# A change to a kernel

A Trainium2 kernel in Tile. Each change is traced through the code before it is run; then its result is given, and at the end why.

## The inputs

From the reference program:

~~~python
D_MODEL = 1024
BATCH = 1
SEQ = 2048
DEPTH = 1
MIX_W = D_MODEL
POOL_W = MIX_W // 2
POOL_GROUPS = 4
POOL_GC = POOL_W // POOL_GROUPS
POOL_WINDOWS = (2, 4, 8, 16)
RWKV_C = MIX_W - POOL_W
HEAD_N = 64
N_HEAD = RWKV_C // HEAD_N
DECAY_LORA = 64
ICLR_LORA = 64
GATE_LORA = 128
SHIFT_COLS = 3 * RWKV_C + DECAY_LORA + ICLR_LORA + GATE_LORA
IN_COLS = POOL_W + SHIFT_COLS
D_FF = ((8 * D_MODEL // 3 + 255) // 256) * 256
RMS_EPS = 1e-6
GN_EPS = 64e-5
kernel_name = "hybrid_pool_rwkv7_adaln_block"
_drawn_inputs = setup_inputs
def setup_inputs(seed: int = 0) -> dict:
    key = jax.random.key(seed)
    ks = iter(jax.random.split(key, 32))
    f32 = jnp.float32
    nrm = lambda shape, s: jax.random.normal(next(ks), shape, f32) * s
    uni = lambda shape, lo, hi: jax.random.uniform(next(ks), shape, f32, lo, hi)
    L, D, C = DEPTH, D_MODEL, RWKV_C
    return {
        "x": nrm((BATCH, SEQ, D), 1.0),
        "c": nrm((BATCH, D), 1.0),
        "ada_w": nrm((L, D, 6 * D), D ** -0.5),
        "ada_b": nrm((L, 6 * D), 0.02),
        "norm1_g": 1.0 + nrm((L, D), 0.02),
        "w_in": nrm((L, D, IN_COLS), D ** -0.5),
        "mu_shift": uni((L, SHIFT_COLS), 0.05, 0.95),
        "pool_w": nrm((L, POOL_GROUPS, POOL_GC, POOL_GC), POOL_GC ** -0.5),
        "pool_scale": 1.0 + nrm((L, POOL_W), 0.1),
        "w0": uni((L, C), -6.0, -1.0),
        "w_decay_up": nrm((L, DECAY_LORA, C), 0.5 * DECAY_LORA ** -0.5),
        "a0": nrm((L, C), 0.1),
        "w_iclr_up": nrm((L, ICLR_LORA, C), 0.5 * ICLR_LORA ** -0.5),
        "w_gate_up": nrm((L, GATE_LORA, C), GATE_LORA ** -0.5),
        "k_k": 0.85 + nrm((L, C), 0.02),
        "k_a": 1.0 + nrm((L, C), 0.02),
        "r_k": nrm((L, C), 0.1),
        "lnx_w": 1.0 + nrm((L, C), 0.02),
        "lnx_b": nrm((L, C), 0.02),
        "w_out": nrm((L, MIX_W, D), MIX_W ** -0.5),
        "norm2_g": 1.0 + nrm((L, D), 0.02),
        "w_ffn_gu": nrm((L, D, 2 * D_FF), D ** -0.5),
        "w_ffn_down": nrm((L, D_FF, D), D_FF ** -0.5),
        "final_g": 1.0 + nrm((D,), 0.02),
    }
def setup_inputs(seed=0):
    import zlib
    import numpy as np
    out = dict(_drawn_inputs(seed))
    spreads = {}
    factors = {'norm1_g': 4.846,
     'w_decay_up': 10.176,
     'a0': 5.698,
     'k_a': 3.525,
     'lnx_w': 200.0,
     'lnx_b': 200.0,
     'norm2_g': 20.513,
     'final_g': 24.374,
     'pool_scale': 6.029,
     'k_k': 64.0}
    for name, (base, spread) in spreads.items():
        noise = np.random.default_rng([zlib.crc32(name.encode()), seed]).standard_normal(out[name].shape)
        drawn = base * np.exp(spread * noise) if base else spread * noise
        out[name] = __import__('jax').numpy.asarray(drawn.astype(out[name].dtype))
    for name, factor in factors.items():
        out[name] = (out[name] * factor).astype(out[name].dtype)
    return out
~~~

## The kernel

This version passes the check below. Parts that the changes do not touch are left out, as marked.

~~~python
import math
import concourse.bass as bass
import concourse.tile as tile
from concourse import mybir
F32 = mybir.dt.float32
F32R = mybir.dt.float32r
AF = mybir.ActivationFunctionType
ALU = mybir.AluOpType
PSUM = bass.MemoryType.PSUM
DRAM = bass.MemoryType.DRAM
D = 1024
T = 2048
KT = D // 128
TB = 512
NB = T // TB
CH = 64
NC = TB // CH
FT = 22
NZ = 18
WINS = (2, 4, 8, 16)
DEC = -0.5 * math.exp(-0.5)
COLS = {}
_o = 0
for _n, _w in (
    ("c", 8), ("n1", 8), ("n2", 8), ("fg", 8), ("ab", 48), ("mu", 14), ("ps", 4), ("w0", 4), ("a0", 4),
    ("kk", 4), ("ka", 4), ("rk", 4), ("lw", 4), ("lb", 4),
):
    COLS[_n] = (_o, _w)
    _o += _w
NCOLS = _o
CONSTS = {}
_o = 0
for _n, _w in (("id", 128), ("gm", 128), ("sm", 512), ("ic", 64)):
    CONSTS[_n] = (_o, _w)
    _o += _w
NCONST = _o
# ... lines 37 to 49 stand in the diff
    nc = tc.nc
    V, S, G, P, Q = nc.vector, nc.scalar, nc.gpsimd, nc.tensor, nc.sync
    dram = tc.alloc_tile_pool(name="dram", bufs=1, space=DRAM)
    keep = tc.alloc_tile_pool(name="keep", bufs=1)
    wp = tc.alloc_tile_pool(name="wp", bufs=1)
    col = keep.tile([128, NCOLS], F32, name="col")
    Q.dma_start(col, io["cols"])
    cst = keep.tile([128, NCONST], F32, name="cst")
    Q.dma_start(cst, io["consts"])
    def C(n):
        o, w = CONSTS[n]
        return cst[:, o : o + w]
    def K(n, i=None):
        o, w = COLS[n]
        return col[:, o : o + w] if i is None else col[:, o + i : o + i + 1]
    ident = C("id")
    one1 = keep.tile([128, 1], F32, name="one1")
    G.memset(one1, 1.0)
    sums = keep.tile([128, 3, 128], F32R, name="sums")
    raw = wp.tile([128, 8, 128], F32, tag="w", bufs=6, name="sums0")
    Q.dma_start(raw[:, 0:2, :], io["sums"])
    S.copy(sums[:, 0:2, :], raw[:, 0:2, :])
    S.activation(sums[:, 2, :], ident, AF.Identity, bias=1.0, scale=0.0)
    bd, cmat = sums[:, 0, :], sums[:, 1, :]
    ones = sums[:, 2, :].bitcast(F32)
    sel = keep.tile([128, 4, 40], F32R, name="sel")
    Q.dma_start(raw[:, 6:8, :], io["sel"])
    S.copy(sel.rearrange("p a h -> p (a h)"), raw[:, 6:8, :].rearrange("p a b -> p (a b)")[:, 0:160])
    selT = keep.tile([128, 4, 128], F32R, name="selT")
    Q.dma_start(raw[:, 2:6, :], io["selT"])
    S.copy(selT, raw[:, 2:6, :])
# ... lines 81 to 87 left out
    dPM = [dram.tile([128, 4, TB], F32, name=f"dPM{b}") for b in range(NB)]
    dX2 = [dram.tile([128, KT, TB], F32, name=f"dX2{b}") for b in range(NB)]
    pcs = keep.tile([128, NB * NC, 4], F32, name="pcs")
    dWI = [dram.tile([2, 128, 8, 128], F32, name=f"dWI{ct}") for ct in range(NZ)]
    def wload(src, n=8):
        raw = wp.tile([128, 8, 128], F32, tag="w", bufs=6, name="wraw")
        Q.dma_start(raw[:, :n, :], src)
        return raw
    def wpair():
        return (wp.tile([128, 8, 128], F32R, tag="w", bufs=6, name=name) for name in ("whi", "wlo"))
    def wsplit(raw, n=8, keep_in=None):
        hi, lo = wpair()
        S.copy(hi[:, :n, :], raw[:, :n, :])
        V.tensor_tensor(lo[:, :n, :], raw[:, :n, :], hi[:, :n, :].bitcast(F32), op=ALU.subtract)
        if keep_in is not None:
            for i, t in enumerate((hi, lo)):
                Q.dma_start(keep_in[i], t.bitcast(F32))
        return hi, lo
    def wsplit_kept(kept):
        hi, lo = wpair()
        for i, t in enumerate((hi, lo)):
            Q.dma_start(t.bitcast(F32), kept[i])
        return hi, lo
    def weights():
        srcs = []
        for b in range(NB):
            pool, first, then = [0, 1, 2, 3], [16, 17, 8, 9, 10, 11], [q + ct for ct in range(4) for q in (4, 12)]
# ... lines 115 to 129 stand in the diff
            with tc.high_priority(offset=100 if n_done > 1 else 2):
                ahead = make()
            if cur:
                yield cur
        yield ahead
    def split_one(src, n, of):
        if of and of[1]:
            return wsplit_kept(dWI[of[0]])
        return wsplit(wload(src, n), n, dWI[of[0]] if of else None)
    def strassen_parts(f):
        own = {}
        def split_pair(src, n):
            hi, lo = (four(F32R, "gw") if n == 2 else two(F32R, [128, 1, 4, 128], "gw") for _ in range(2))
            S.copy(hi, src)
            V.tensor_tensor(lo, src, hi.bitcast(F32), op=ALU.subtract)
            return hi, lo
        def halves(raw):
            return raw.rearrange("p (h k) m -> p h k m", h=2)
        def gate():
            own["g"], own["u"] = halves(wload(io["w_gu"][f])), halves(wload(io["w_gu"][FT + f]))
            return split_pair(own["g"], 2)
        def pair():
            return halves(wp.tile([128, 8, 128], F32, tag="w", bufs=6, name="ws"))
# ... lines 153 to 178 stand in the diff
    def parts(pool, tag, src, bufs, n=TB, eng=None):
        hi = pool.tile([128, n], F32R, tag=tag, name="hi", bufs=bufs)
        lo = pool.tile([128, n], F32R, tag=tag, name="lo", bufs=bufs)
        S.copy(hi, src)
        (eng or V).tensor_tensor(lo, src, hi.bitcast(F32), op=ALU.subtract)
        return hi, lo
    def zero_rows(hl):
        S.activation(hl, C("sm")[:, 0 : hl.shape[1]], AF.Copy, scale=0.0)
    def stack(hl, src):
        S.copy(hl, src)
        V.tensor_tensor(hl[0:8], src[0:8], hl[0:8].bitcast(F32), op=ALU.subtract)
    eps = keep.tile([128, 2], F32, name="eps")
    G.memset(eps[:, 0:1], 1e-6)
    G.memset(eps[:, 1:2], 64e-5)
    cact = keep.tile([128, 8], F32, name="cact")
    th8 = keep.tile([128, 8], F32, name="th8")
    S.activation(th8, K("c"), AF.Tanh, scale=0.5)
    V.scalar_tensor_tensor(th8, th8, 1.0, K("c"), op0=ALU.add, op1=ALU.mult)
    V.tensor_scalar(cact, th8, 0.5, None, op0=ALU.mult)
    omm = keep.tile([128, 14], F32, name="omm")
    V.tensor_scalar(omm, K("mu"), -1.0, 1.0, op0=ALU.mult, op1=ALU.add)
    halves = keep.tile([128, 16], F32, name="halves")
    w0h, a0h, kah, kao = (halves[:, 4 * i : 4 * i + 4] for i in range(4))
    V.tensor_scalar(w0h, K("w0"), 0.5, None, op0=ALU.mult)
    V.tensor_scalar(a0h, K("a0"), 0.5, None, op0=ALU.mult)
    V.tensor_scalar(kah, K("ka"), 0.5, None, op0=ALU.mult)
    V.tensor_scalar(kao, K("ka"), -0.5, 1.0, op0=ALU.mult, op1=ALU.add)
    mod = keep.tile([128, 48], F32, name="mod")
    gs = keep.tile([128, 16], F32, name="gs")
    G1, G2 = gs[:, 0:8], gs[:, 8:16]
    def ada_steps(acc, psum, ptag, pbufs, j, tile_of):
        for k in range(KT):
            w = tile_of(k)
            if k == 0:
                V.tensor_scalar(acc, w, cact[:, k : k + 1], None, op0=ALU.mult)
            else:
                V.scalar_tensor_tensor(acc, w, cact[:, k : k + 1], acc, op0=ALU.mult, op1=ALU.add)
            yield
        ps = psum.tile([128, TB], F32, tag=ptag, name="ada", bufs=pbufs)
        for m in range(8):
            P.matmul(ps[:, m : m + 1], acc[:, m * 128 : m * 128 + 128], one1, start=True, stop=True)
        V.tensor_tensor(mod[:, 8 * j : 8 * j + 8], ps[:, 0:8], K("ab")[:, 8 * j : 8 * j + 8], op=ALU.add)
    def rms_scale(pool, psum, ptag, pbufs, xs, last=False):
        acc = pool.tile([128, TB], F32, tag="rs", name="acc", bufs=1)
        sums = [acc]
        for k in range(KT):
            if k == 0:
                S.square(acc, xs[k])
            else:
                sq = pool.tile([128, TB], F32, tag="nt", name="sq", bufs=2)
                S.square(sq, xs[k])
                if last and k == KT - 1:
                    sums.append(sq)
                else:
                    G.tensor_tensor(acc, acc, sq, op=ALU.add)
        ps = lambda: psum.tile([128, TB], F32, tag=ptag, name="ms", bufs=pbufs)
        r4, ps = rms_column(sums, ps()), ps()
        rms_spread(r4, ps, None if last else acc)
        return ps if last else acc
    def rms_column(sums, ps):
        for j in range(4):
            for i, s in enumerate(sums):
                P.matmul(ps[:, j : j + 1], s[:, 128 * j : 128 * j + 128], one1, start=i == 0, stop=i + 1 == len(sums))
        r4 = keep.tile([128, 4], F32, tag="r4", name="r4", bufs=7)
        S.activation(r4, ps[:, 0:4], AF.Sqrt, bias=eps[:, 0:1], scale=1.0 / D)
        V.reciprocal(r4, r4)
        return r4
    def rms_spread(r4, ps, rs):
        for j in range(4):
            P.matmul(ps[:, 128 * j : 128 * j + 128], r4[:, j : j + 1].to_broadcast([128, 128]), ident, start=True, stop=True)
        if rs is not None:
            S.copy(rs, ps)
    def norm(xs, rs, gain):
        for k in range(KT):
            V.scalar_tensor_tensor(xs[k], xs[k], gain[:, k : k + 1], rs, op0=ALU.mult, op1=ALU.mult)
    def split(xs, shift, hh, hl):
        with tc.high_priority(offset=400):
            for k in range(KT):
                sh = shift[:, k : k + 1]
                S.activation(hh[k], xs[k], AF.Identity, bias=sh)
                V.scalar_tensor_tensor(hl[k], xs[k], sh, hh[k].bitcast(F32), op0=ALU.add, op1=ALU.subtract)
    def invert(pool, N, e):
        W = pool.tile([128, 32, 32], F32, tag="W", name="W", bufs=1)
        G.memset(W, 0.0)
        G.memset(W.rearrange("p a b -> p (a b)")[:, 0:1024:33], 1.0)
        for t in range(31, 0, -1):
# ... lines 265 to 273 left out
            e.tensor_tensor(W[:, 0:t, t:32], W[:, 0:t, t:32], tv, op=ALU.add)
        return W
    pe0 = tc.alloc_tile_pool(name="pe0", bufs=1, reuse_waits="tile")
    p0 = tc.alloc_tile_pool(name="p0", bufs=1, reuse_waits="tile")
    r0 = tc.alloc_tile_pool(name="r0", bufs=1, side="right", reuse_waits="tile")
    ps0 = tc.alloc_tile_pool(name="ps0", bufs=1, space=PSUM)
    psr = tc.alloc_tile_pool(name="psr", bufs=1, side="right", space=PSUM)
    turn = [0]
    def load_x(b):
        xs = []
        for k in range(KT):
            xt = pe0.tile([128, TB], F32, tag="xt", name="xt", bufs=8)
            Q.dma_start(xt, io["xT"][k, :, b * TB : (b + 1) * TB])
            xs.append(xt)
        return xs
    def ada_load(j, tags):
        get = []
        for tag in tags:
            bufs = {"zk": 4, "tmp": 4, "hh": KT, "hl": KT}.get(tag)
            if bufs:
                pool = p0 if bufs == 4 else r0
                get += [[pool.tile([128, 512], F32, tag=tag, name="adaw", bufs=bufs) for _ in range(4)] for _ in range(bufs // 4)]
# ... lines 296 to 299 left out
        for h in range(2):
            for k in range(KT):
                Q.dma_start(get[h][k], io["ada"][j, k][:, 4 * h : 4 * h + 4, :].rearrange("p a b -> p (a b)"))
        return get
    def ada_first(j, get):
        acc = pe0.tile([128, 1024], F32, tag="W", name="aacc", bufs=1)
        for h in range(2):
            a = acc[:, 512 * h : 512 * h + 512]
            ps = ps0.tile([128, TB], F32, tag="lo", name="ada", bufs=2)
            for m in range(4):
                P.matmul(ps[:, m : m + 1], get[h][0][:, m * 128 : m * 128 + 128], cact[:, 0:1], start=True, stop=True)
            for k in range(1, KT):
# ... lines 312 to 314 left out
                else:
                    V.scalar_tensor_tensor(a, t, cact[:, k : k + 1], a, op0=ALU.mult, op1=ALU.add)
            for m in range(4, 8):
                P.matmul(ps[:, m : m + 1], a[:, m * 128 - 512 : m * 128 - 384], one1, start=True, stop=True)
            c = slice(8 * j + 4 * h, 8 * j + 4 * h + 4)
            V.tensor_tensor(mod[:, c], ps[:, 0:4], K("ab")[:, c], op=ALU.add)
            V.tensor_tensor(mod[:, c], ps[:, 4:8], mod[:, c], op=ALU.add)
            if j == 1:
                g = slice(4 * h, 4 * h + 4)
                V.scalar_tensor_tensor(G1[:, g], mod[:, c], 1.0, K("n1")[:, g], op0=ALU.add, op1=ALU.mult)
# ... lines 325 to 327 left out
    rs = rms_scale(pe0, ps0, "lo", 2, xs)
    norm(xs, rs, G1)
    with tc.high_priority(offset=30):
        ada_first(0, shift1)
    def ada_rest():
        acc = pe0.tile([128, 1024], F32, tag="W", name="aacc", bufs=1)
        yield from ada_steps(acc, ps0, "lo", 2, 2, lambda k: wload(io["ada"][2, k]).rearrange("p a b -> p (a b)"))
    def ada_parts(j, acc_tile, w_tile, psum, n):
        for h in range(8 // n):
            acc = acc_tile()
            for k in range(KT):
                w = w_tile()
                Q.dma_start(w, io["ada"][j, k][:, n * h : n * h + n, :].rearrange("p a b -> p (a b)"))
                if k == 0:
                    V.tensor_scalar(acc, w, cact[:, k : k + 1], None, op0=ALU.mult)
                else:
                    V.scalar_tensor_tensor(acc, w, cact[:, k : k + 1], acc, op0=ALU.mult, op1=ALU.add)
                yield
            ps = psum()
            for m in range(n):
                P.matmul(ps[:, m : m + 1], acc[:, m * 128 : m * 128 + 128], one1, start=True, stop=True)
            c = slice(8 * j + n * h, 8 * j + n * h + n)
            V.tensor_tensor(mod[:, c], ps[:, 0:n], K("ab")[:, c], op=ALU.add)
    def ada_second():
        for j in (4, 3):
            yield from ada_parts(
                j,
                lambda: box["qn"].tile([128, 256], F32, tag="aacc", name="aacc", bufs=1),
                lambda: box["qn"].tile([128, 256], F32, tag="adaw", name="adaw", bufs=2),
                lambda: psr.tile([128, TB], F32, tag="mm", name="ada", bufs=2),
                2,
            )
        V.scalar_tensor_tensor(G2, mod[:, 32:40], 1.0, K("n2"), op0=ALU.add, op1=ALU.mult)
    rest = ada_rest()
    zv = p0.tile([128, 4, 64], F32, tag="tmp", name="zv", bufs=4)
    G.memset(zv, 0.0)
    Q.dma_start(dV[:, :, 0:64], zv)
    carry = [p0.tile([128, 16], F32, name=f"carry{i}") for i in range(2)]
    halo = [r0.tile([128, 4, 16], F32, name=f"halo{i}") for i in range(2)]
    G.memset(carry[0], 0.0)
    G.memset(halo[0], 0.0)
# ... lines 369 to 371 left out
    for b in range(NB):
        hh, hl = ([r0.tile([128, TB], F32R, tag=tag, name=tag, bufs=KT) for _ in range(KT)] for tag in ("hh", "hl"))
        split(xs, mod[:, 0:8], hh, hl)
        def project(ct, b=b):
            w = next(stream)
# ... lines 377 to 388 left out
        def shifted(ct, tag, bufs=1):
            j = ct - 4
            ps = project(ct)
            t1 = tmp_tile("t1")
# ... lines 393 to 400 left out
        def pool_out(g, b=b):
            pm = psr.tile([128, TB], F32, tag="mm", name="pm", bufs=2)
# ... lines 403 to 437 left out
        S.activation(xg, xg, AF.Tanh, scale=0.5)
        V.tensor_scalar(xg, xg, 0.5, 0.5, op0=ALU.mult, op1=ALU.add)
# ... lines 440 to 452 left out
        for ct in range(4):
            zk = shifted(8 + ct, "zk", 4)
            sq = tmp_tile("sqk")
# ... lines 456 to 465 left out
        if b + 1 < NB:
            xs = load_x(b + 1)
            rs = rms_scale(pe0, ps0, "lo", 2, xs)
# ... lines 469 to 473 left out
        N = p0.tile([128, 32, 32], F32, name="N")
        for ct in range(4):
# ... lines 476 to 507 left out
            P.matmul(pn, selT[:, ct, :], nkp, start=True, stop=True)
            V.scalar_tensor_tensor(kn, zk, K("kk", ct), pn, op0=ALU.mult, op1=ALU.mult)
# ... lines 510 to 515 left out
            Q.dma_start(dAR[b][:, :, ct, :].rearrange("c p t -> p c t"), ar2)
            q = p0.tile([128, TB], F32, name="q")
            S.activation(q, tha, AF.Identity, bias=kao[:, ct : ct + 1], scale=kah[:, ct : ct + 1])
            V.tensor_tensor(q, q, zk, op=ALU.mult)
            V.scalar_tensor_tensor(kn, tha, 1.0, kn, op0=ALU.add, op1=ALU.mult)
# ... lines 521 to 524 left out
            G.tensor_tensor(bh, bk2, pp[:, :, CH : CH + 1].to_broadcast([128, NC, 128]), op=ALU.mult)
            Q.dma_start(dBH[b][:, :, ct, :].rearrange("c p t -> p c t"), bh)
            V.scalar_tensor_tensor(q, zr, K("rk", ct), q, op0=ALU.mult, op1=ALU.mult)
            bonus = parts(p0, "hl2", q, 2, eng=G)
            if ct % 2 == 0:
                gm = p0.tile([128, 2, NC, 2, 128], F32, name="gm")
            for hf in range(2):
                ps = [ps0.tile([128, 4, 128], F32, tag="gr", name="gr", bufs=2) for _ in range(2)]
                with tc.high_priority(offset=100):
                    for c in range(4):
                        for par in range(2):
                            r = slice(64 * par, 64 * par + 64)
                            turned = P.matmul(
                                ps[par][:, c, :], bk2[r, 4 * hf + c, :], ar2[r, 4 * hf + c, :], start=True, stop=True
                            )
                if hf == 0:
                    pb = small_psum("pb")
                    with tc.issue_after(turned.ins):
# ... lines 543 to 545 left out
                    Q.dma_start(dBV[b][:, ct, :], bv)
                for par in range(2):
                    V.tensor_tensor(gm[:, ct % 2, 4 * hf : 4 * hf + 4, par, :], ps[par], gmask, op=ALU.mult)
            Q.dma_start(
                dGM[b][:, :, ct].rearrange("c p a t -> p c (a t)"), gm[:, ct % 2].rearrange("p c a t -> p c (a t)")
            )
            if ct % 2 == 1:
                g5 = gm.rearrange("p x c a t -> p (x c a) t")
                for bi in range(2):
                    q0 = 64 * bi + 32 * (ct // 2)
                    r = slice(32 * bi, 32 * bi + 32)
                    last = V.transpose(N[q0 : q0 + 32, :, :], g5[r, :, r].rearrange("p u t -> p t u"))
        if b == 0:
            Q.dma_start(dN[0], invert(pe0, N, V))
        else:
            Q.dma_start(dN[b], N)
    for _ in rest:
        pass
# ... lines 564 to 573 left out
    G.memset(Sb[0], 0.0)
    G.memset(Sb[1], 0.0)
    for tag, shape, bufs in (("N1", [128, 32, 32], 1), ("W", [128, 32, 32], 1), ("itmp", [128, 256], 1), ("m11", [32, 4, NC, 2, 32], 2)):
        for _ in range(bufs):
            pe1.tile(shape, F32, tag=tag, name=tag, bufs=bufs)
    MT = pe1.tile([128, 4, NC, 2, 64], F32, name="MT", bufs=1)
    for i in range(2):
        G.memset(MT[64 * i + 32 : 64 * i + 64].rearrange("p a c h t -> p (a c h) t")[:, :, 0:32], 0.0)
    def diagonals(b):
        N = pe1.tile([128, 32, 32], F32, tag="N1", name="N1", bufs=1)
        Q.dma_start(N, dN[b])
        W = invert(pe1, N, G) if b else N
        yield
# ... lines 587 to 589 left out
        mm = m11.rearrange("p a c h t -> p (a c h) t")
        for g in range(2):
            us = slice(32 * g, 32 * g + 32)
            for bi in range(2):
# ... lines 594 to 599 left out
                yield
            V.transpose(mm[:, us, :].rearrange("p u j -> p j u"), W[32 * g : 32 * g + 32])
            yield
    def chunk(b, c, m11, yh, yl):
# ... lines 604 to 608 left out
        Q.dma_start(g, dGM[b][c].rearrange("p x a t -> p (x a) t"))
        a = p1.tile([128, 4, 128], F32, tag="car", name="car")
        Q.dma_start(a, dAR[b][c])
        bh = p1.tile([128, 4, 128], F32, tag="cbh", name="cbh")
        Q.dma_start(bh, dBH[b][c])
        v = p1.tile([128, 4, 128], F32, tag="cv", name="cv")
        Q.dma_start(v, dV[:, :, cc * CH : cc * CH + 128])
        qs = p1.tile([128, 8, 32], F32, tag="qs", name="qs")
        ps = ps1.tile([128, 8, 32], F32, tag="gr", name="pq", bufs=1)
        for h in range(8):
            P.matmul(ps[hi, h, :], g[0:32, h, 32:64], m11[:, h // 2, c, h % 2, :], start=True, stop=True)
        S.copy(qs[hi], ps[hi])
        ps = ps1.tile([128, 8, 32], F32, tag="gr", name="pq2", bufs=1)
        for h in range(8):
            P.matmul(ps[lo, h, :], qs[hi, h, :], MT[hi, h // 2, c, h % 2, 32:64], start=True, stop=True)
        S.copy(MT[lo, :, c, :, 32:64], ps[lo].rearrange("p (a h) t -> p a h t", h=2))
        uv = p1.tile([128, 8, 64], F32, tag="uv", name="uv")
        ps = ps1.tile([128, 4, 128], F32, tag="tr", name="trv")
        for pr in range(4):
            P.transpose(ps[:, pr, :], v[:, pr, :], ident)
        S.copy(uv[64:128].rearrange("p h i -> p (h i)"), ps[64:128].rearrange("p a b -> p (a b)"))
        bt = p1.tile([128, 8, 64], F32, tag="bt", name="bt")
        ps = ps1.tile([128, 4, 128], F32, tag="tr", name="trb")
        for pr in range(4):
            P.transpose(ps[:, pr, :], bh[:, pr, :], ident)
        S.copy(bt.rearrange("p h i -> p (h i)"), ps.rearrange("p a b -> p (a b)"))
        pss = p1.tile([128, 4, 64], F32, tag="pss", name="pss")
        for par in range(2):
            r = slice(64 * par, 64 * par + 64)
            G.tensor_tensor(pss[r], sb[r, :, r], pcs[r, cc, :].unsqueeze(2).to_broadcast([64, 4, 64]), op=ALU.mult)
        with tc.high_priority(offset=100):
            px = ps1.tile([128, 8, 64], F32, tag="px", name="px")
            for h in range(8):
                box["first"] = P.matmul(px[o : o + 64, h, :], g[64:128, h, 0:64], uv[64:128, h, :], start=h == 0, stop=False, skip_group_check=True)
            for pr in range(4):
                P.matmul(
# ... lines 645 to 650 left out
            for h in range(8):
                P.matmul(pu[0:64, h, :], mt[:, h // 2, c, h % 2, :], xx[o : o + 64, h, :], start=True, stop=True)
            S.copy(uv[0:64], pu[0:64])
            pn = ps1.tile([128, 4, 64], F32, tag="us", name="pn")
            for h in range(8):
                r = slice(64 * (h % 2), 64 * (h % 2) + 64)
                P.matmul(pn[r, h // 2, :], bt[:, h, :], uv[:, h, :], start=True, stop=True)
            for par in range(2):
                r = slice(64 * par, 64 * par + 64)
                box["add"] = V.tensor_tensor(sn[r, :, r], pn[r], pss[r], op=ALU.add)
        py = ps1.tile([128, 4, 64], F32, tag="py", name="py")
        for pr in range(4):
            P.matmul(py[:, pr, :], sb[:, pr, :], a[:, pr, 64:128], start=pr == 0, stop=False, skip_group_check=True)
        for h in range(8):
            r = slice(64 * (h % 2), 64 * (h % 2) + 64)
            P.matmul(py[r, h // 2, :], uv[:, h, :], g[:, h, 64:128], start=False, stop=h >= 6, skip_group_check=True)
        t = slice(c % 4 * CH, c % 4 * CH + CH)
        S.copy(yh[:, :, t], py)
        V.tensor_tensor(yl[:, :, t], py, yh[:, :, t].bitcast(F32), op=ALU.subtract)
    HB = TB // 2
    def into(hi, lo, t):
        S.copy(hi, t)
        V.tensor_tensor(lo, t, hi.bitcast(F32), op=ALU.subtract)
    def mixer_norm(b, hf, yh, yl, mh, ml):
        cols = slice(hf * HB, hf * HB + HB)
        def all4(name):
            return box["qn"].tile([128, 4, HB], F32, tag=name, name=name, bufs=1)
        bv, gg, ce, sq = all4("bv1"), all4("gg1"), all4("ce1"), all4("sq1")
        Q.dma_start(bv, dBV[b][:, :, cols])
        Q.dma_start(gg, dG[b][:, :, cols])
        for c2 in (slice(0, 2), slice(2, 4)):
# ... lines 682 to 684 left out
            S.square(sq[:, c2, :], pc)
        hi = box["qn"].tile([128, 4, HB], F32R, tag="sqh", name="sqh", bufs=1)
        lo = box["qn"].tile([128, 4, HB], F32R, tag="sql", name="sql", bufs=1)
        into(hi, lo, sq)
        pv = ps1.tile([40, HB], F32, tag="gn", name="pv", bufs=1)
        for ct in range(4):
            P.matmul(pv, sel[:, ct, :], hi[:, ct, :], start=ct == 0, stop=False)
            P.matmul(pv, sel[:, ct, :], lo[:, ct, :], start=False, stop=ct == 3)
        sd = box["qn"].tile([40, HB], F32, tag="sd", name="sd", bufs=1)
        S.activation(sd, pv, AF.Sqrt, bias=eps[0:40, 1:2], scale=1.0 / 64)
        for t in (slice(0, 128), slice(128, 256)):
            V.reciprocal(sd[:, t], sd[:, t])
        stack(sp[0:40], sd)
        for c2 in (0, 2):
            pb = ps1.tile([128, 2, HB], F32, tag="gn", name="pr", bufs=1)
            for ct in (c2, c2 + 1):
                P.matmul(pb[:, ct - c2, :], selT[:, ct, :], sp, start=True, stop=True)
            for ct in (c2, c2 + 1):
                x = ce[:, ct, :]
                V.scalar_tensor_tensor(x, x, K("lw", ct), pb[:, ct - c2, :], op0=ALU.mult, op1=ALU.mult)
# ... lines 705 to 742 stand in the diff
    inv = {}
    second = ada_second()
    with tc.issue_after(last.ins):
        for _ in diagonals(0):
            pass
    for b in range(NB):
        steps = diagonals(b + 1) if b + 1 < NB else iter(())
        for hf in range(2):
            yh = p1y.tile([128, 4, HB], F32R, tag="yh", name="yh")
            yl = p1y.tile([128, 4, HB], F32R, tag="yl", name="yl")
            for c in range(4 * hf, 4 * hf + 4):
                chunk(b, c, inv[b], yh, yl)
                with tc.issue_after(box["add"].ins):
                    for _ in range((1, 0, 0, 2, 2, 2, 0, 0)[c]):
                        next(steps, None)
                if b == 0 and hf == 0:
                    next(last_pool_mixer)
                elif c + 1 < 4 * hf + 4:
                    out_after(b * NC + c)
                if b * NC + c >= 6:
                    with tc.issue_after(box["add"].ins):
                        for _ in range(3):
                            next(second, None)
            if b == 0 and hf == 0:
                next(last_pool_mixer, None)
                r0.release()
                r1 = box["q"] = tc.alloc_tile_pool(name="r1", bufs=1, side="right", reuse_waits="tile")
                r1n = box["qn"] = tc.alloc_tile_pool(name="r1n", bufs=1, side="right", reuse_waits="tile")
# ... lines 771 to 777 stand in the diff
    for _ in second:
        pass
    ps1.release()
    r1n.release()
    p1y.release()
    p1.release()
    pe1.release()
    p2 = box["p2"] = tc.alloc_tile_pool(name="p2", bufs=1, reuse_waits="tile")
    ps2 = tc.alloc_tile_pool(name="ps2", bufs=1, space=PSUM, reuse_waits="tile")
    dA = [dram.tile([2, 128, TB], F32, name=f"dA{f}") for f in range(FT)]
    NAMES = ("b11", "b21", "b22", "t1", "t2", "t3", "t4")
# ... lines 789 to 795 stand in the diff
            r = p2.tile([128, TB], F32, tag="rs", name="rs", bufs=2)
# ... lines 797 to 802 stand in the diff
                x = q[i, j] = temp("x2t")
                kk = k + 4 * i
                Q.dma_start(x, dX2[2 * s + j][:, kk, :])
                V.scalar_tensor_tensor(x, x, G2[:, kk : kk + 1], rs[j], op0=ALU.mult, op1=ALU.mult)
                S.activation(x, x, AF.Identity, bias=mod[:, 24 + kk : 25 + kk])
            row = {}
            def halves_of(n, t):
# ... lines 810 to 829 stand in the diff
                P.matmul(
                    ps, w[e][:, i, k, :], ops[k][name][x], start=start and k == 0 and n == 0, stop=k == 3 and n == 2,
                    skip_group_check=True,
                )
    def gate_up(f, ops):
        a, d, b = psum("ga"), psum("gd"), psum("gb")
        w = next(stream)
        product(a, w, 0, ops, "b11", True)
# ... lines 838 to 850 stand in the diff
        product(d, w, 0, ops, "b22", False)
        V.tensor_tensor(g1, d, g1, op=ALU.add)
        product(a, w, 1, ops, "t3", False)
        V.tensor_tensor(up1, a, up1, op=ALU.add)
        w = next(stream)
        yield
        product(a, w, 0, ops, "t4", False)
        for j, (g, up) in enumerate(((g1, up1), (g0, a))):
            th = temp("th")
            S.activation(th, g, AF.Tanh, scale=0.5)
            V.scalar_tensor_tensor(th, th, 1.0, g, op0=ALU.add, op1=ALU.mult)
            V.scalar_tensor_tensor(th, th, 0.5, up, op0=ALU.mult, op1=ALU.mult)
            Q.dma_start(dA[f][1 - j], th)
    def halves_of_a(s):
        ahead = None
        for b in range(2):
            for f in range(FT):
                cur = ahead
                with tc.high_priority(offset=100):
                    t = two(F32, [128, TB], "ar")
                    Q.dma_start(t, dA[f][b])
                    a = four(F32R, "a").rearrange("p h k m -> p h (k m)")
                    ahead = a[:, 0], a[:, 1]
                    into(*ahead, t)
                if cur:
                    yield cur
# ... lines 877 to 928 stand in the diff
            unit = gate_up(f, ops)
# ... lines 930 to 949 stand in the diff
        5,
        lambda: p2.tile([128, TB], F32, tag="rs", name="aacc", bufs=2)[:, 0:256],
        lambda: p3.tile([128, 256], F32, tag="adaw", name="adaw", bufs=2),
        lambda: psr.tile([128, TB], F32, tag="mm", name="ada", bufs=2),
# ... lines 954 to 973 stand in the diff
    psr.release()
    wp.release()
    keep.release()
    dram.release()
def layouts(i):
    import numpy as np
    f = np.float32
    def cols(a, n):
        return np.asarray(a, f).reshape(n, 128).T
    w_in = np.asarray(i["w_in"], f)[0].reshape(KT, 128, NZ, 128).transpose(2, 1, 0, 3)
    w_gu = np.asarray(i["w_ffn_gu"], f)[0].reshape(KT, 128, 2 * FT, 128).transpose(2, 1, 0, 3)
    w_out = np.asarray(i["w_out"], f)[0].reshape(KT, 128, KT, 128).transpose(2, 1, 0, 3)
    w_dn = np.asarray(i["w_ffn_down"], f)[0].reshape(FT, 128, KT, 128)
    ada = np.asarray(i["ada_w"], f)[0].reshape(KT, 128, 6, 8, 128).transpose(2, 0, 1, 3, 4)
    lora = np.concatenate(
        [
            np.pad(np.asarray(i["w_decay_up"], f)[0], ((0, 64), (0, 0))),
            np.pad(np.asarray(i["w_iclr_up"], f)[0], ((64, 0), (0, 0))),
# ... lines 992 to 995 left out
    parts = [
        ("c", i["c"]), ("n1", i["norm1_g"]), ("n2", i["norm2_g"]), ("fg", i["final_g"]), ("ab", i["ada_b"]),
# ... lines 998 to 1003 left out
    same = (s[:, None] // 64) == (t[None, :] // 64)
# ... lines 1005 to 1016 left out
    return {
        "xT": np.asarray(i["x"], f)[0].T.reshape(KT, 128, T),
        "ada": ada, "cols": allcols, "consts": consts, "sums": np.stack([blk, eye - blk / f(64)], axis=1),
        "sel": np.pad(sel.reshape(128, 160), ((0, 0), (0, 96))).reshape(128, 2, 128),
        "selT": np.pad(sel.transpose(2, 1, 0), ((0, 88), (0, 0), (0, 0))), "w_in": w_in, "w_out": w_out, "w_gu": w_gu, "w_dn": w_dn,
        "lora": lora.reshape(128, 12, 128), "poolw": np.asarray(i["pool_w"], f)[0].transpose(1, 0, 2),
    }
def kernel(**inputs):
# ... lines 1025 to 1027 left out
    arrays = {k: np.ascontiguousarray(v, dtype=np.float32) for k, v in layouts(inputs).items()}
    nc = bacc.Bacc("TRN2", target_bir_lowering=False, num_devices=1)
    io = {k: nc.dram_tensor(k, a.shape, F32, kind="ExternalInput").ap() for k, a in arrays.items()}
    io["outT"] = nc.dram_tensor("outT", (KT, 128, T), F32, kind="ExternalOutput").ap()
    with tile.TileContext(nc, schedule_with_timeline_sim=True) as tc:
        build(tc, io)
    r = run_bass_kernel_spmd(nc, [arrays], core_ids=[0])
    return np.ascontiguousarray(np.asarray(r.results[0]["outT"]).reshape(D, T).T).reshape(1, T, D)
~~~

## The check

Each version is built for the chip and then run in the instruction-level simulator with its race detector on. The run must end, and the outputs must be finite and agree with the reference within bounds. A version can fail by a data race, a semaphore race, a deadlock, NaN or inf, wrong values, a read of memory that it has not written, or a refusal by the build. The simulator fills memory that was never written with NaN and refuses most reads of bytes that still belong to an earlier tile. Tile gives a tile its slot at its first write; tiles of one tag take their slots in the order in which the code first writes them, while other ready work may be reordered; a deadlock over slots is found when the kernel is built.

## Change 1, to the kernel above

~~~diff
--- before.py
+++ after.py
@@ -37,13 +37,13 @@
 def out_plan():
     left = [[(part, b, m) for b in range(NB) for m in range(KT)] for part in range(2)]
     plan = {c: [left[part].pop(0) for part in range(2) for _ in range(OUT_COUNTS[part].get(c, 0))] for c in range(4, 32)}
-    plan["pool"], plan["rest"] = left
+    plan["rest"] = left[0] + left[1]
     return plan
 def spread(n, lo, hi):
     return {c: (n * (c - lo + 1)) // (hi - lo) - (n * (c - lo)) // (hi - lo) for c in range(lo, hi)}
 OUT_COUNTS = (
-    {**spread(10, 4, 12), **spread(8, 12, 20), **spread(6, 20, 32)},
-    {**spread(8, 10, 17), **spread(8, 18, 25), **spread(8, 26, 32)},
+    {**spread(9, 4, 12), **spread(7, 12, 22)},
+    {**spread(8, 10, 17), **spread(8, 18, 24), **spread(8, 24, 29)},
 )
 OUT_PLAN = out_plan()
 def build(tc, io):
@@ -115,15 +115,13 @@
             srcs += [(io["w_in"][ct], 8, ct, b) for ct in (first + pool + then if b + 1 < NB else first + then + pool)]
         def out(units):
             return [(io["w_out"][m][:, 4 * part : 4 * part + 4, :], 4) for part, _, m in units]
-        for key, units in OUT_PLAN.items():
-            if key != "rest":
-                srcs += out(units)
-        srcs += out(OUT_PLAN["rest"])
+        for units in OUT_PLAN.values():
+            srcs += out(units)
         todo = [(lambda src=src, n=n, of=of: split_one(src, n, of)) for src, n, *of in srcs]
         for _ in range(NB // 2):
             for f in range(FT):
                 todo += strassen_parts(f)
-            todo += [(lambda src=io["w_dn"][f]: wsplit(wload(src))) for _ in range(2) for f in range(FT)]
+            todo += [(lambda src=io["w_dn"][f]: wsplit(wload_four(src))) for _ in range(2) for f in range(FT)]
         ahead = None
         for n_done, make in enumerate(todo):
             cur = ahead
@@ -153,26 +151,30 @@
         def s12():
             g, u = own["g"], own["u"]
             t = own["s"] = pair()
-            G.tensor_tensor(t[:, 0], u[:, 0], u[:, 1], op=ALU.add)
-            G.tensor_tensor(t[:, 1], t[:, 0], g[:, 0], op=ALU.subtract)
+            V.tensor_tensor(t[:, 0], u[:, 0], u[:, 1], op=ALU.add)
+            V.tensor_tensor(t[:, 1], t[:, 0], g[:, 0], op=ALU.subtract)
             return split_pair(t, 2)
         def s43():
             g, u = own["g"], own["u"]
             t = pair()
-            G.tensor_tensor(t[:, 0], g[:, 1], own["s"][:, 1], op=ALU.subtract)
-            G.tensor_tensor(t[:, 1], g[:, 0], u[:, 0], op=ALU.subtract)
+            V.tensor_tensor(t[:, 0], g[:, 1], own["s"][:, 1], op=ALU.subtract)
+            V.tensor_tensor(t[:, 1], g[:, 0], u[:, 0], op=ALU.subtract)
             return split_pair(t, 2)
         return [gate, s12, s43, lambda: split_pair(own["u"][:, 1:2], 1)]
     box = {}
     stream = weights()
     def four(dt, name):
         return box["p2"].tile([128, 2, 4, 128], dt, tag="four", name=name, bufs=7)
+    def wload_four(src):
+        raw = four(F32, "wraw").rearrange("p h k m -> p (h k) m")
+        Q.dma_start(raw, src)
+        return raw
     def two(dt, shape, name):
         return box["p3"].tile(shape, dt, tag="two", name=name, bufs=4)
     def mm3(ps, w, x, start, stop):
         P.matmul(ps, w[0], x[0], start=start, stop=False)
         P.matmul(ps, w[0], x[1], start=False, stop=False)
-        P.matmul(ps, w[1], x[0], start=False, stop=stop)
+        box["mm"] = P.matmul(ps, w[1], x[0], start=False, stop=stop)
     def mm2(ps, w, x):
         P.matmul(ps, w, x[0], start=True, stop=False)
         P.matmul(ps, w, x[1], start=False, stop=True)
@@ -705,38 +707,45 @@
                 V.scalar_tensor_tensor(x, x, K("lb", ct), bv[:, ct, :], op0=ALU.add, op1=ALU.add)
         V.tensor_tensor(ce, ce, gg, op=ALU.mult)
         into(mh[:, :, cols], ml[:, :, cols], ce)
-    rwkv_part, pool_part = {}, {}
+    rwkv_part, pool_part, done = {}, {}, set()
     box["r4"] = {}
+    def rms_of_done():
+        b = box.pop("squares", None)
+        if b is not None:
+            box["r4"][b] = rms_column([box["acc"]], psr.tile([128, TB], F32, tag="mm", name="ms0", bufs=2))
     def out_proj(units):
-        for part, b, m in units:
+        for i, (part, b, m) in enumerate(units):
+            if i == 1 or m == 0:
+                rms_of_done()
             if part == 0 and m == 0:
-                mh = box["q"].tile([128, 4, TB], F32R, tag="mph", name="mph", bufs=1)
-                ml = box["q"].tile([128, 4, TB], F32R, tag="mpl", name="mpl", bufs=1)
-                pool_part[b] = mh, ml
+                pool_part[b] = [[box["q"].tile([128, TB], F32R, tag="mp", name="mp", bufs=8) for _ in range(4)] for _ in range(2)]
                 for g in range(4):
-                    t = box["q"].tile([128, TB], F32, tag="xr", name="pm", bufs=4)
-                    Q.dma_start(t, dPM[b][:, g, :])
-                    into(mh[:, g, :], ml[:, g, :], t)
+                    t = box["q"].tile([128, TB], F32, tag="pm", name="pm", bufs=2)
+                    with tc.high_priority(offset=100):
+                        Q.dma_start(t, dPM[b][:, g, :])
+                        into(pool_part[b][0][g], pool_part[b][1][g], t)
             mh, ml = (rwkv_part if part else pool_part)[b]
             w = next(stream)
-            xr = box["q"].tile([128, TB], F32, tag="xr", name="xr", bufs=4)
-            Q.dma_start(xr, dX2[b][:, m, :] if part else io["xT"][m, :, b * TB : (b + 1) * TB])
+            second = (1 - part, b, m) in done
+            done.add((part, b, m))
+            xr = box["q"].tile([128, TB], F32, tag="xr", name="xr", bufs=3)
+            Q.dma_start(xr, dX2[b][:, m, :] if second else io["xT"][m, :, b * TB : (b + 1) * TB])
             ps = psr.tile([128, TB], F32, tag="mm", name="po", bufs=2)
             for k in range(4):
-                mm3(ps, (w[0][:, k, :], w[1][:, k, :]), (mh[:, k, :], ml[:, k, :]), k == 0, k == 3)
+                mm3(ps, (w[0][:, k, :], w[1][:, k, :]), (mh[k], ml[k]), k == 0, k == 3)
             V.scalar_tensor_tensor(
                 xr, ps, mod[:, 16 + m : 17 + m], xr, op0=ALU.mult, op1=ALU.add
             )
             Q.dma_start(dX2[b][:, m, :], xr)
-            if part:
+            if second:
                 if m == 0:
                     box["acc"] = box["q"].tile([128, TB], F32, tag="acc0", name="acc0", bufs=1)
-                sq = box["q"].tile([128, TB], F32, tag="sq0", name="sq0", bufs=1) if m else box["acc"]
+                sq = box["q"].tile([128, TB], F32, tag="pm", name="sq0", bufs=2) if m else box["acc"]
                 S.square(sq, xr)
                 if m:
-                    G.tensor_tensor(box["acc"], box["acc"], sq, op=ALU.add)
+                    V.tensor_tensor(box["acc"], box["acc"], sq, op=ALU.add)
                 if m == KT - 1:
-                    box["r4"][b] = rms_column([box["acc"]], psr.tile([128, TB], F32, tag="mm", name="ms0", bufs=2))
+                    box["squares"] = b
     def out_after(cc):
         with tc.issue_after(box["first"].ins):
             out_proj(OUT_PLAN[cc])
@@ -771,7 +780,7 @@
             if hf == 0:
                 mh = r1.tile([128, 4, TB], F32R, tag="mh", name="mh", bufs=1)
                 ml = r1.tile([128, 4, TB], F32R, tag="ml", name="ml", bufs=1)
-                rwkv_part[b] = mh, ml
+                rwkv_part[b] = [[t[:, k, :] for k in range(4)] for t in (mh, ml)]
             mixer_norm(b, hf, yh, yl, mh, ml)
             if (b, hf) != (0, 0):
                 out_after(b * NC + 4 * hf + 3)
@@ -789,7 +798,7 @@
     def psum(name):
         return ps2.tile([128, TB], F32, tag="gu", name=name, bufs=6)
     def temp(name):
-        return p2.tile([128, TB], F32, tag="t", name=name, bufs=7)
+        return p2.tile([128, TB], F32, tag="t", name=name, bufs=6)
     def operands(s):
         rs = []
         for b in (2 * s, 2 * s + 1):
@@ -797,6 +806,7 @@
             rms_spread(box["r4"][b], psr.tile([128, TB], F32, tag="mm", name="ms", bufs=2), r)
             rs.append(r)
         ops = []
+        yield ops
         for k in range(4):
             q = {}
             for i, j in ((0, 0), (0, 1), (1, 1), (1, 0)):
@@ -810,20 +820,20 @@
                 pool = p2 if k < 3 else box["p3"]
                 row[n] = tuple(pool.tile([128, TB], F32R, tag=f"{n}{k}{e}", name=n, bufs=1) for e in "hl")
                 into(*row[n], t)
-            def less(n, x, y, eng=V):
+            def less(n, x, y):
                 t = temp("tt")
-                eng.tensor_tensor(t, x, y, op=ALU.subtract)
+                V.tensor_tensor(t, x, y, op=ALU.subtract)
                 halves_of(n, t)
                 return t
             halves_of("b11", q[0, 0])
             t1 = less("t1", q[0, 1], q[0, 0])
-            less("t3", q[1, 1], q[0, 1], G)
+            less("t3", q[1, 1], q[0, 1])
             halves_of("b22", q[1, 1])
             t2 = less("t2", q[1, 1], t1)
             halves_of("b21", q[1, 0])
             less("t4", q[1, 0], t2)
             ops.append(row)
-            yield ops
+            yield
     def product(ps, w, i, ops, name, start):
         for k in range(4):
             for n, (e, x) in enumerate(((0, 0), (0, 1), (1, 0))):
@@ -838,13 +848,13 @@
         yield
         g0 = temp("g0")
         S.copy(g0, a)
-        w2 = next(stream)
-        product(d, w2, 0, ops, "t1", True)
+        product(b, w, 1, ops, "b21", True)
+        box["g0"] = V.tensor_tensor(g0, b, g0, op=ALU.add)
+        w = next(stream)
+        product(d, w, 0, ops, "t1", True)
         up1 = temp("up1")
         S.copy(up1, d)
-        product(b, w, 1, ops, "b21", True)
-        V.tensor_tensor(g0, b, g0, op=ALU.add)
-        product(a, w2, 1, ops, "t2", False)
+        product(a, w, 1, ops, "t2", False)
         g1 = temp("g1")
         S.copy(g1, a)
         w = next(stream)
@@ -877,52 +887,62 @@
         yield ahead
     def mm_bank(name):
         return psr.tile([128, TB], F32, tag="mm", name=name, bufs=2)
-    def down(b, acts, before):
+    def mm_bank(name):
+        return psr.tile([128, TB], F32, tag="mm", name=name, bufs=2)
+    def down(b, acts, before, make=None):
         ps = [psum("dn") for m in range(6)] + [mm_bank("dn")]
         hl, ws, x3 = [], [], []
         last = b + 1 == NB
+        apart = FT - 2 if last else FT
         def products(m, f):
             mm3(ps[m], (ws[f][0][:, m, :], ws[f][1][:, m, :]), hl[f], f == 0, f == FT - 1)
         for f in range(FT):
             ws.append(next(stream))
             hl.append(next(acts))
-            if f < FT - 2:
-                for m in range(KT - (f < 3)):
+            if f < apart:
+                for m in range(KT - (f < 2)):
                     products(m, f)
-            if f == 2:
-                before()
+            if f == 1:
+                with tc.issue_after(box["mm"].ins):
+                    next(before, None)
                 ps.append(mm_bank("dn"))
-                for i in range(3):
+                for i in range(2):
                     products(KT - 1, i)
+            elif f > 2:
+                with tc.issue_after(box["mm"].ins):
+                    next(before, None)
+            if make and f in (4, 7, 10, 13):
+                next(make)
+            if f == 15:
+                for m in range(KT):
+                    x3.append(temp("x3") if m < 6 else p3.tile([128, TB], F32, tag="x7", name="x3", bufs=2))
+                    Q.dma_start(x3[m], dX2[b][:, m, :])
         acc = p2.tile([128, TB], F32, tag="rs", name="acc", bufs=2)
         sums = [acc]
         for m in range(KT):
-            products(m, FT - 2)
-            products(m, FT - 1)
+            for f in range(apart, FT):
+                products(m, f)
             with tc.high_priority(offset=100):
-                xr = two(F32, [128, TB], "xr2")
-                Q.dma_start(xr, dX2[b][:, m, :])
-                o = temp("x3") if m < 7 else p3.tile([128, TB], F32, tag="x7", name="x3", bufs=1)
-                V.scalar_tensor_tensor(o, ps[m], mod[:, 40 + m : 41 + m], xr, op0=ALU.mult, op1=ALU.add)
-            x3.append(o)
+                V.scalar_tensor_tensor(x3[m], ps[m], mod[:, 40 + m : 41 + m], x3[m], op0=ALU.mult, op1=ALU.add)
             sq = two(F32, [128, TB], "sq") if m else acc
-            S.square(sq, o)
+            S.square(sq, x3[m])
             if m and last and m == KT - 1:
                 sums.append(sq)
             elif m:
-                G.tensor_tensor(acc, acc, sq, op=ALU.add)
-        banks = [mm_bank("ms") for _ in range(1 + last)]
-        def last_norm():
-            rms_spread(rms_column(sums, banks[0]), banks[-1], None if last else acc)
-            rs = banks[-1] if last else acc
-            for m in range(KT):
-                if last and m == KT - 1:
-                    V.scalar_tensor_tensor(x3[m], x3[m], K("fg", m), rs, op0=ALU.mult, op1=ALU.mult)
-                else:
-                    S.activation(x3[m], x3[m], AF.Copy, scale=K("fg", m))
-                    (G if m % 3 == 2 and not last else V).tensor_tensor(x3[m], x3[m], rs, op=ALU.mult)
-                Q.dma_start(io["outT"][m, :, b * TB : (b + 1) * TB], x3[m])
-        return last_norm
+                V.tensor_tensor(acc, acc, sq, op=ALU.add)
+        return last_norm(b, x3, acc, sums, [mm_bank("ms") for _ in range(1 + last)])
+    def last_norm(b, x3, acc, sums, banks):
+        last = len(banks) > 1
+        rms_spread(rms_column(sums, banks[0]), banks[-1], None if last else acc)
+        rs = banks[-1] if last else acc
+        for m in range(KT):
+            yield
+            if last and m == KT - 1:
+                V.scalar_tensor_tensor(x3[m], x3[m], K("fg", m), rs, op0=ALU.mult, op1=ALU.mult)
+            else:
+                S.activation(x3[m], x3[m], AF.Copy, scale=K("fg", m))
+                V.tensor_tensor(x3[m], x3[m], rs, op=ALU.mult)
+            Q.dma_start(io["outT"][m, :, b * TB : (b + 1) * TB], x3[m])
     def units(s, ops, earlier):
         before = None
         for f in range(FT):
@@ -930,20 +950,30 @@
             next(unit)
             if before:
                 next(before, None)
-            else:
-                earlier()
+            if f == 0:
+                next(earlier, None)
             next(unit)
+            with tc.issue_after(box["g0"].ins):
+                for _ in range(2):
+                    next(earlier, None)
             before = unit
             if s == 0 and f >= 2:
                 next(gate_row, None)
                 next(gate_row, None)
         next(before, None)
     make = operands(0)
-    out_proj(OUT_PLAN["pool"])
-    rows, n = OUT_PLAN["rest"], len(OUT_PLAN["rest"])
-    for i in range(3):
+    rows = OUT_PLAN["rest"]
+    with tc.issue_after(box["first"].ins):
+        out_proj(rows[:8])
+    with tc.issue_after(box["add"].ins):
+        ops = next(make)
         next(make)
-        out_proj(rows[n * i // 3 : n * (i + 1) // 3])
+        out_proj(rows[8:16])
+    next(make)
+    out_proj(rows[16:20])
+    next(make)
+    out_proj(rows[20:])
+    rms_of_done()
     r1.release()
     p3 = box["p3"] = tc.alloc_tile_pool(name="p3", bufs=1, side="right", reuse_waits="tile")
     gate_row = ada_parts(
@@ -954,20 +984,23 @@
         2,
     )
     with tc.high_priority(offset=300):
-        ops = next(make)
-    later = lambda: None
+        next(make)
+    later = iter(())
     for s in range(2):
         units(s, ops, later)
-        later = lambda: None
+        later = iter(())
+        make = None
         if s == 0:
             for _ in gate_row:
                 pass
-            for ops in operands(1):
-                pass
+            make = operands(1)
+            ops = next(make)
         acts = halves_of_a(s)
         for b in (2 * s, 2 * s + 1):
-            later = down(b, acts, later)
-    later()
+            later = down(b, acts, later, make)
+            make = None
+    for _ in later:
+        pass
     p3.release()
     p2.release()
     ps2.release()
~~~

### Trace

1. The hunks in order.
 - `out_plan`, `OUT_COUNTS`: the units per chunk, and "pool" is merged into "rest".
 - `weights`: the order of `out` sources; `w_dn` raws move from `wp` tag "w" to `p2` tag "four".
 - `s12`, `s43`: G to V. `wload_four` is new; `box["mm"]` names the last matmul of `mm3`.
 - `out_proj`: tag "mp" bufs 8 for mph/mpl, tag "pm" bufs 2, "xr" 4 to 3, a `done` set, delayed `rms_of_done`.
 - `rwkv_part`: lists of slices. `temp`: tag "t" 7 to 6.
 - `operands`: an extra yield of the empty `ops`; V instead of G.
 - `gate_up`: the b product comes earlier, and `box["g0"]` is recorded.
 - `down`, `last_norm`: x3 is preloaded by DMA at f=15, "x7" 1 to 2, `last_norm` becomes a generator.
 - `units` and the tail: `earlier` is stepped under `issue_after`; operands(1) is made inside `down`.

2. Plan counts. Part 0 has 9+7=16 units (b=0,1) and part 1 has 24 (b=0,1,2). "rest" is 16 units of part 0 (b=2,3), then 8 of part 1 (b=3). The tail takes [:8], [8:16], [16:20], [20:], which is 24. Stream order follows `OUT_PLAN.values()`, with chunks 4..31 first, and `out_after` uses the same order. The weights match their units.

3. Is `second` right, with `dX2` written before it is read? For b=0, part 0 runs at chunks 4..11 and part 1 at 10..16. Part 0 has cumulative 9k//8 and reaches m=6 at c=10, while part 1 does m=0 there. For b=1, part 0 does m=1 at c=13 and m=7 at c=21; part 1 does m=0 at c=18 and m=4 at c=21, always behind. For b=2, part 1 runs at 24..28 and part 0 is second in "rest". For b=3, part 0 comes first. Each read of `dX2` has an earlier write of the same (b, m), so `second` closes the question.

4. Does `box["acc"]` survive until `rms_of_done`? `squares`=0 is set at c=16. c=17 has one unit with i=0 and m=4, so no flush. c=18 begins with m=0, hence `if i == 1 or m == 0` flushes before a new acc0. b=1 flushes at c=24, b=2 at rows[8], b=3 by the explicit call. Closed.

5. The "mp" slots: eight tiles per b, and part 0's b values never interleave. At c=11 the last unit of b=0 (m=7) precedes b=1, m=0 in code, so the old readers all precede the new first writes. "mh" has bufs 1: b=3's is first written after chunk 27, while b=2's units end at c=28. That write waits for the c=28 matmuls, which need the old mh, their weights and chunk 28's `first`, not b=3's mh. No cycle is visible.

6. Space. In `q`, mph+mpl was 8+8 KiB and "mp" is 8×2 KiB; xr loses 2 KiB, sq0 loses 2 KiB and pm adds 4 KiB. "t" loses 2 KiB and "x7" adds 2 KiB. Net growth is none.

7. Operands. The first `next` gives the empty list and four further ones fill k=0..3. For s=0 the calls are `ops = next(make)`, then three, then one after p3 exists. For s=1 the four come at f=4,7,10,13 of down(0), so `ops` is full before units(1). Temps per k: four x2t, t1, t3, t2, t4. The seventh, t2, needs a slot; q[0,0] was read last by "b11" and t1, both earlier. Six slots suffice here.

8. Banks in `down`: ps[6] takes one "mm" slot at f=0. The previous norm's ms bank takes the other at f=1, through `next(before, None)`, and ps[7] follows. The column and spread share one bank for a block that is not last, and `S.copy(rs, ps)` frees it. Closed for down(0) to down(1).

9. x3 in `down`. At f=15, `x3.append(temp("x3") if m < 6 else p3.tile(...))` and the DMA writes all eight. Six take tag "t", which now has `bufs=6`; two take "x7". In down(1), does norm(0) free its six first? `before` steps at f=1 and then at each f>2: f=3 does m=0, f=10 does m=7. All are freed before f=15 in code order. Closed.

10. Next, norm(1) passes as `later` into units(1). After down(1) the six "t" slots hold x3[0..5] of b=1. Each is released only after `V.tensor_tensor(x3[m], x3[m], rs, op=ALU.mult)` and the store to `outT`. Is any "t" tile first written before those?

11. Units(1), f=0, by hand. `next(unit)` runs b11, with no temp. `before` is None. `if f == 0: next(earlier, None)` starts `last_norm`: it does rms_column and rms_spread, then enters the loop and stops at the `yield` that stands before m=0's body. No x3 is touched. Then `next(unit)` runs the second stage: `g0 = temp("g0")`, `S.copy(g0, a)`, the b21 product and `box["g0"] = V.tensor_tensor(g0, b, g0, op=ALU.add)`, then up1 and g1, two more temps.

12. Only now come `with tc.issue_after(box["g0"].ins)` and two `next(earlier, None)`, m=0 and m=1. The block puts an edge to that V add on every V instruction it traces. The multiply of x3[0] is on V, so it must come after the g0 add. m=2,3 follow at f=1 behind f=1's add, later still.

13. Could reordering break this? The multiply of x3[0] would need to go ahead of the g0 copy, and the scheduler may move ready work. But the edge is explicit: multiply(x3[0]) after add(g0), add(g0) after `S.copy(g0, a)`, and that first write needs a "t" slot. All six slots are x3[0..5], and none is freed without its own multiply, each of which is behind this add or a later one. The `S.activation` on x3 is not held by the edge, but it frees nothing.

14. Is a seventh slot, or a tile already free, available? `temp` says `bufs=6`. Every earlier "t" tile (g0, up1, g1, th, operand temps, norm(0)) gave its slot to these six, which all got slots at f=15, and x3[0] stays live until its store. With the former 7, g0 would have had one spare slot for its add. Six leave none, so the cycle is closed and holds on every schedule.

15. Remaining places. `wload_four` uses `p2`, which exists before the `w_dn` entries are made. The V subtractions in s12/s43 and `less` work on SBUF tiles, legal for V. PSUM operands remain with S and V, one per instruction; the Trainium skill's PSUM page allows a VectorE instruction at most one PSUM tensor input, and the g0 add has b in PSUM and g0 in SBUF. `rwkv_part` slices match `mh[k]`. In the last block `apart`=20 leaves the products of f=20,21 to the tail as before. Nothing else fails.

16. Weighing. The reuse of `dX2`, the "mp" slots and the banks close in steps 3, 5 and 8. The slot cycle between `S.copy(g0, a)` and the V multiplies of `last_norm` behind `box["g0"]` in units(1) is certain, and it is met when the kernel is built, before any run could show values. The forecast is a deadlock over the slots of tag "t".

Verdict before the run: it deadlocks (chance of passing: 4 in 100).

### Result

The version deadlocked.

~~~text
DeadlockException: Deadlock detected!
Tile x3_19792 (needed by I-19793, InstDMACopy from kernel.py::919) is waiting for a slot of tag 'x7' of pool 'p3' (bufs=2); all of that tag's slots are held by x3_16026, x3_16028.
Tile g0_16303 (needed by I-16304, InstTensorCopy from kernel.py::850) is waiting for a slot of tag 't' of pool 'p2' (bufs=6); all of that tag's slots are held by x3_16014, x3_16016, x3_16018, x3_16020, x3_16022, x3_16024.
Tile gw_16460 (needed by I-16462, InstTensorTensor from kernel.py::142) is waiting for a slot of tag 'four' of pool 'p2' (bufs=7); all of that tag's slots are held by gw_16275, gw_16276, gw_16321, gw_16322, gw_16403, gw_16404, gw_16459.
Tile gw_16629 (needed by I-16631, InstTensorCopy from kernel.py::141) is waiting for a slot of tag 'two' of pool 'p3' (bufs=4); all of that tag's slots are held by gw_16353, gw_16354, gw_16491, gw_16492.
Tile wraw_16661 (needed by I-16662, InstDMACopy from kernel.py::94) is waiting for a slot of tag 'w' of pool 'wp' (bufs=6); all of that tag's slots are held by wraw_16521, wraw_16523, wraw_16659, ws_16456, ws_16538, ws_16594.
If the tiles on a line above must be live at the same time, raise bufs= for their tag or give some of them another tag.
  line 1065, in kernel: with tile.TileContext(nc, schedule_with_timeline_sim=True) as tc:
~~~

## Trying a fix

Steps 11 to 14 found it: g0_16303 waits on tag 't' (bufs=6), held by x3_16014 to x3_16024, whose multiplies stand behind `box["g0"]`. The other four lines likely follow from it. With `bufs=` and the tags as they are, a repair must free slots before that copy, and in all enough for up1, g1 and the first th.

~~~diff
--- before.py
+++ after.py
@@ -952,5 +952,6 @@
                 next(before, None)
             if f == 0:
-                next(earlier, None)
+                for _ in range(4):
+                    next(earlier, None)
             next(unit)
             with tc.issue_after(box["g0"].ins):
~~~

Four steps start the norm and trace m=0 to 2 with no edge to an add, so g0, up1 and g1 have slots. m=3 and 4 wait only for the add of f=0, which gives th two more before the g0 of f=1. The six remaining steps finish by f=2. No tile or byte is added. The risk is a later fault in down(2) or down(3) that the deadlock hid, or a race; neither shows in the printed code. Chance of passing: 83 in 100.

The patched version passed the check.

The run confirms that the cycle is gone and shows no second fault; it is the simulator's run, not a chip's. The patch cures the fault: three x3 tiles can be freed with no edge to `box["g0"]`. It gives up the change's ordering for m=0 to 2. The multiplies of m=3 to 7 stay behind a g0 add, each that of one or two values of f earlier than in the change: m=3 and 4 behind f=0's, m=5 and 6 behind f=1's, m=7 behind f=2's. The forecast's "six remaining steps" is off: bodies m=3 to 7 are five. Its "wait only for the add" omits `rs`.

## Why change 1 failed

The rule is that a NoSync edge from `issue_after` binds like data when slots are given out: work that frees a tag's last slots must not be ordered behind a write that needs one. It comes from the code and the message. Before the change, `earlier()` was called whole, with no such edge, ahead of the second `next(unit)`, so x3 tiles could be freed with no g0 needed.

On a chip. The build stops while the instructions are being ordered, so no program exists and nothing reaches a chip.

The trace in hindsight. The forecast of the trace was right, and steps 11 to 14 decided it.

Step 14's "With the former 7, g0 would have had one spare slot for its add" holds for this version's six x3 tiles, but does not describe the old code: the old `down` put x3 on tag 't' for m < 7, seven tiles, which fills seven slots as well. Nor would a seventh slot alone have been enough here: g0, up1, g1 and the four remaining x3 tiles would fill it, while the first th is written before the g0 of f=1, behind whose add the next x3 multiply stands.

The failed build did not settle the doubts about `dX2`, "mp" and the banks in `down`. The patched version keeps those lines and passed the check.

To carry over. When work that frees a tag's slots is put under `issue_after` an instruction, check whether that instruction, or one it depends on, first needs a slot of the same tag while the tiles to be freed hold all of them.
